# A change to a kernel

A Trainium2 kernel in raw Bass. Each change is traced through the code before it is run; then its result is given, and at the end why.

## The inputs

From the reference program:

~~~python
D_MODEL = 2048
BATCH = 1
SEQ = 512
DEPTH = 1
HEAD_DIM = 64
N_HEADS_A = 16
N_HEADS_B = 16
N_KV_B = 2
REP_B = N_HEADS_B // N_KV_B
D_A = N_HEADS_A * HEAD_DIM
D_B = N_HEADS_B * HEAD_DIM
D_KV_B = N_KV_B * HEAD_DIM
D_MIX = D_A + D_B
IN_COLS = 3 * D_A + D_B + 2 * D_KV_B
N_ALIBI = N_HEADS_A + N_HEADS_B
DILATED_CFG = ((128, 1), (512, 4), (2048, 16))
SWA_WINDOW = 128
BLK = 128
D_FF = -(-(8 * D_MODEL) // (3 * 256)) * 256
EPS = 1e-6
kernel_name = "hybrid_dilated_swa_sink_alibi"
_drawn_inputs = setup_inputs
def setup_inputs(seed: int = 0) -> dict:
    key = jax.random.key(seed)
    ks = jax.random.split(key, 12)
    f32 = jnp.float32
    x = jax.random.normal(ks[0], (BATCH, SEQ, D_MODEL), f32)
    attn_norm = 1.0 + 0.05 * jax.random.normal(ks[1], (DEPTH, D_MODEL), f32)
    w_in = jax.random.normal(ks[2], (DEPTH, D_MODEL, IN_COLS), f32) * D_MODEL ** -0.5
    sinks = 0.5 * jax.random.normal(ks[3], (DEPTH, N_HEADS_B), f32)
    out_norm_a = 1.0 + 0.05 * jax.random.normal(ks[4], (DEPTH, D_A), f32)
    out_norm_b = 1.0 + 0.05 * jax.random.normal(ks[5], (DEPTH, D_B), f32)
    w_out = jax.random.normal(ks[6], (DEPTH, D_MIX, D_MODEL), f32) * D_MIX ** -0.5
    ffn_norm = 1.0 + 0.05 * jax.random.normal(ks[7], (DEPTH, D_MODEL), f32)
    w_gate = jax.random.normal(ks[8], (DEPTH, D_MODEL, D_FF), f32) * D_MODEL ** -0.5
    w_up = jax.random.normal(ks[9], (DEPTH, D_MODEL, D_FF), f32) * D_MODEL ** -0.5
    w_down = jax.random.normal(ks[10], (DEPTH, D_FF, D_MODEL), f32) * D_FF ** -0.5
    final_norm = 1.0 + 0.05 * jax.random.normal(ks[11], (D_MODEL,), f32)
    return {"x": x, "attn_norm": attn_norm, "w_in": w_in, "sinks": sinks,
            "out_norm_a": out_norm_a, "out_norm_b": out_norm_b, "w_out": w_out,
            "ffn_norm": ffn_norm, "w_gate": w_gate, "w_up": w_up, "w_down": w_down,
            "final_norm": final_norm}
def setup_inputs(seed=0):
    import zlib
    import numpy as np
    out = dict(_drawn_inputs(seed))
    spreads = {}
    factors = {}
    for name, (base, spread) in spreads.items():
        noise = np.random.default_rng([zlib.crc32(name.encode()), seed]).standard_normal(out[name].shape)
        drawn = base * np.exp(spread * noise) if base else spread * noise
        out[name] = __import__('jax').numpy.asarray(drawn.astype(out[name].dtype))
    for name, factor in factors.items():
        out[name] = (out[name] * factor).astype(out[name].dtype)
    return out
~~~

## The kernel

This version passes the check below. Parts that the changes do not touch are left out, as marked.

~~~python
import numpy as np
import concourse.bass as bass
from concourse import mybir
from concourse.alu_op_type import AluOpType as ALU
ACT = mybir.ActivationFunctionType
AX_X = mybir.AxisListType.X
F32 = mybir.dt.float32
F32R = mybir.dt.float32r
BYTES = 4
P = 128
SEQ = 512
D = 2048
DH = 64
HEADS = 16
D_A = HEADS * DH
D_KV = 2 * DH
IN_COLS = 3 * D_A + D_A + 2 * D_KV
FF = 5632
EPS = 1e-6
NT = SEQ // P
KD = D // P
NC = D // SEQ
PAIRS = HEADS // 2
RING = 4
AHEAD = RING - 1
UNIT = 512
# ... lines 27 to 30 left out
U_PAIR = 8
U_OUT = U_PAIR + 16 * PAIRS
U_DOWN = U_OUT + 64
TILES = FF // P
# ... lines 35 to 47 left out
LOOP_G = 6
BANK_Q, BANK_K, BANK_V = 0, 1, 4
BANK_S = (2, 3)
BANK_PT, BANK_O = 5, 7
# ... lines 52 to 59 stand in the diff
BOTH, CROSS, OTHER, SPREAD = 0, 1, 2, 3
SPREAD_T = 27
S_A = [(3, 2, 0, 0, 512, 768), (2, 3, 0, 0, 384, 384), (0, 3, 384, 0, 128, 0), (1, 2, 0, 0, 256, 128)]
S_B = [(0, 2, 0, 0, 128, 0), (1, 2, 128, 0, 256, 128), (2, 3, 0, 128, 256, 384), (3, 3, 256, 256, 256, 640)]
E_A = {b: (e, k0) for b, _, _, k0, _, e in S_A}
E_B = {b: (e, k0) for b, _, _, k0, _, e in S_B}
PT_A = [[(0, (0, 1, 2, 3), 0)], [(1, (1, 2, 3), 0), (3, (3,), 384)], [(2, (2, 3), 0)]]
# ... lines 67 to 74 stand in the diff
        size = int(np.prod(shape[1:])) * BYTES
        t = nc.alloc_sbuf_tensor_at(name, shape, dt, offset=place)
        if at is None:
            spot[0] = place + (size + 31) // 32 * 32
        assert place + size <= nc.sbuf_usable_end, name
        ends[name] = place + size
        return t
    ends = {}
    ident = sb("ident", [P, P])
    ones = sb("ones", [P, P])
    gains = sb("gains", [P, 2 * KD + 2 * PAIRS])
# ... lines 86 to 90 left out
    sums = sb("sums", [P, NT, NC])
    total = sb("total", [P, NT])
    mean = sb("mean", [P, 8])
    inv = sb("inv", [P, 8])
# ... lines 95 to 98 left out
    raw = sb("raw", [P, RING, UNIT])
    w_hi = sb("w_hi", [P, RING, UNIT], F32R)
    w_lo = sb("w_lo", [P, RING, UNIT], F32R)
    place_x = spot[0]
    h_hi = sb("h_hi", [P, KD, SEQ], F32R)
    place_y = spot[0]
    h_lo = sb("h_lo", [P, KD, SEQ], F32R)
    place_o = spot[0]
    o_t = sb("o_t", [P, 2 * PAIRS, SEQ])
    place_g = spot[0]
    act_hi = sb("act_hi", [P, 4, SEQ], F32R)
# ... lines 110 to 116 stand in the diff
    k_both = {"A": [sb(f"kA_both{h}", [P, SEQ], F32R) for h in range(2)], "B": [sb("kB_both", [P, SEQ], F32R)] * 2}
# ... lines 118 to 123 stand in the diff
    bias = sb("bias", [P, SEQ])
    probs = [sb(f"probs{i}", [P, 10 * P]) for i in range(2)]
    pt_hi = sb("pt_hi", [P, 2, SEQ], F32R)
    pt_lo = sb("pt_lo", [P, 2, SEQ], F32R)
    squares = sb("squares", [P, SEQ])
# ... lines 129 to 134 stand in the diff
    T_SIZE, RAW_SIZE, S_SIZE = 14336, 9216, 7168
    place_t1 = place_x + 8192
    place_raw1, place_raw0 = place_t1 + T_SIZE, place_t1 + T_SIZE + RAW_SIZE
    place_s = place_raw0 + RAW_SIZE
# ... lines 139 to 166 left out
    g_fin = sb("g_fin", [P, D], at=place_att)
    o_fin = sb("o_fin", [P, NC, SEQ], at=place_att + 8192)
    last_hi = sb("last_hi", [P, 12, SEQ], F32R, at=place_att + 16384)
    last_lo = sb("last_lo", [P, 12, SEQ], F32R, at=place_att + 40960)
    bank = [nc.alloc_psum_tensor(f"bank{i}", [P, 512], F32) for i in range(8)]
    def sem(name):
# ... lines 173 to 185 stand in the diff
    kb_hi_done, kb_lo_done = sem("kb_hi_done"), sem("kb_lo_done")
    vt_ready, va_hi_done, va_lo_done = sem("vt_ready"), sem("va_hi_done"), sem("va_lo_done")
    vbt_ready, vb_all_done = sem("vbt_ready"), sem("vb_all_done")
    vb_hi_done, vb_lo_done, zero_done = sem("vb_hi_done"), sem("vb_lo_done"), sem("zero_done")
    k_rest_zero = sem("k_rest_zero")
    s_ready, bias_done, low_done, sunk = sem("s_ready"), sem("bias_done"), sem("low_done"), sem("sunk")
    exp_done, sink_done, den_done, inv_den_done = sem("exp_done"), sem("sink_done"), sem("den_done"), sem("inv_den_done")
    p_ready, pt_ready, pt_hi_done, pt_lo_done = sem("p_ready"), sem("pt_ready"), sem("pt_hi_done"), sem("pt_lo_done")
    pv_done, o_low_done, o_sq_done, o_taken, sq_added = sem("pv_done"), sem("o_low_done"), sem("o_sq_done"), sem("o_taken"), sem("sq_added")
    ssq_ready, act_hi_done, act_lo_done = sem("ssq_ready"), sem("act_hi_done"), sem("act_lo_done")
    grp_ready, grp_taken, y_done = sem("grp_ready"), sem("grp_taken"), sem("y_done")
    gs_done, silu_done, act_done = sem("gs_done"), sem("silu_done"), sem("act_done")
    x_spilled = [sem(f"x_spilled{n}") for n in range(NC)]
    x_back = [sem(f"x_back{n}") for n in range(NC)]
    s_raw_done, s_sum_done, s_hi_done, s_lo_done = sem("s_raw_done"), sem("s_sum_done"), sem("s_hi_done"), sem("s_lo_done")
    t_loaded = [sem(f"t_loaded{r}") for r in range(RING_T)]
    t_sum_done, t_hi_done, t_lo_done, t_used = sem("t_sum_done"), sem("t_hi_done"), sem("t_lo_done"), sem("t_used")
    crossed_done, post_done = sem("crossed_done"), sem("post_done")
    gu_stored = [sem(f"gu_stored{r}") for r in range(2)]
    gu_loaded = [sem(f"gu_loaded{k}") for k in range(CHUNK)]
    neg_gain_done, sign_done = sem("neg_gain_done"), sem("sign_done")
# ... lines 207 to 225 stand in the diff
        if n == 0:
            return w_hi[:, k, :], w_lo[:, k, :]
        return last_hi[:, 4 * n + k - 4, :], last_lo[:, 4 * n + k - 4, :]
    def mix_act(k):
# ... lines 230 to 243 left out
    def double_loads(r, g, d):
        for dst, w in ((t_raw[r][:, 0:2, :, :], w_gate2), (t_raw[r][:, 7:9, :, :], w_up2)):
            yield (dst.rearrange("p j q c -> p (j q) c"),
                   w[512 * d:512 * (d + 1), bass.ds(g * P, P)].rearrange("(k p) c -> p k c", p=P))
    @block.sync
    def _(sp):
# ... lines 250 to 273 stand in the diff
                    load(U_OUT // 4 + 4 * g + n, k, w_out2[bass.ds(g * 512 + P * k, P), 512 * n:512 * (n + 1)])
        for n in range(NC):
            for k in range(8):
                load((U_OUT + 32 + 8 * n + k) // 4, k % 4, w_out2[D_A + P * k:D_A + P * (k + 1), 512 * n:512 * (n + 1)])
        def load_double(i, j):
# ... lines 279 to 281 left out
            sp.wait_ge(t_lo_done, 24 * i + j - 2)
            for dst, src in loads:
                sp.dma_start(dst, src).then_inc(t_loaded[r], 16)
        def store_gu(i, gj):
            dst = gu_mid[bass.ds(LOOP_G * i + gj, 1), :, :].rearrange("o p c -> p (o c)")
# ... lines 287 to 289 left out
        for dst, src in double_loads(2, 0, 2):
# ... lines 291 to 298 left out
        def load_gu(i, k):
            src = gu_mid[bass.ds(8 * i + k, 1), :, :].rearrange("o p c -> p (o c)")
# ... lines 301 to 347 left out
        for t in range(NT - 1):
            sp.wait_ge(scaled, t + 1)
            sp.dma_start(out2[P * t:P * (t + 1), :], x_res[:, t, :]).then_inc(stored, 16)
        sp.wait_ge(scaled, NT)
        sp.dma_start(out2[P * (NT - 1):SEQ, 0:D // 2], x_res[:, NT - 1, 0:D // 2]).then_inc(stored, 16)
        sp.wait_ge(stored, 16 * (NT + 1))
    @block.tensor
    def _(pe):
        def three(out_ap, st_hi, st_lo, mv_hi, mv_lo, start, stop):
# ... lines 357 to 369 stand in the diff
                b = mix_bank(n, q)
                for t in range(NT):
                    mm = nc.tensor.transpose(b[:, P * t:P * (t + 1)], x_mix[n][:, t, P * q:P * (q + 1)], ident[:, :])
                mm.then_inc(xt_ready, 1)
        def spread_r(wide, count, b):
            pe.wait_ge(wide_done, count)
            for t in range(NT):
                mm = nc.tensor.matmul(bank[b][:, P * t:P * (t + 1)], wide[:, t, :], ident[:, :], start=True, stop=True)
            mm.then_inc(rbc_ready, 1)
        def tall_unit(u4, j, b, hh, hl):
            pe.wait_ge(w_lo_done, 4 * u4 + j + 1)
            for k in range(4):
# ... lines 382 to 387 stand in the diff
            nc.tensor.matmul(b[:, :], ah[:, ts], w_hi[:, slot, :], start=first, stop=False, skip_group_check=True)
            nc.tensor.matmul(b[:, :], ah[:, ts], w_lo[:, slot, :], start=False, stop=False, skip_group_check=True)
            return nc.tensor.matmul(b[:, :], al[:, ts], w_hi[:, slot, :], start=False, stop=last, skip_group_check=True)
        def out_unit(g, s):
            n, k = s // 4, s % 4
            pe.wait_ge(w_lo_done, U_OUT + 16 * g + s + 1)
            if n == 0:
                pe.wait_ge(act_lo_done, 4 * g + k + 1)
            for t in range(NT):
# ... lines 397 to 400 left out
                mm = wide_products(t, bank[BANK_G[t]], act_hi[:, k, :], act_lo[:, k, :], k, k, k == 0, k == 3)
# ... lines 402 to 404 left out
        def mix_unit(n, k):
# ... lines 406 to 409 left out
            for t in range(NT):
# ... lines 411 to 414 left out
                mm = wide_products(t, mix_bank(n, t), ah, al, k, k % 4, k == 0, k == 7)
# ... lines 416 to 486 left out
        def attend(s, a, kv):
# ... lines 488 to 547 left out
                weigh_v(a, 2, 1)
                turn_p(a, 3, 1)
            if s == 15:
                weigh_v(a, 3, 0)
# ... lines 552 to 560 stand in the diff
                for j in range(4):
# ... lines 562 to 599 stand in the diff
        with pe.Fori(5, PAIRS) as p:
            pair(p, p - 1, 1)
        for g in range(2):
            for s in range(16):
# ... lines 604 to 606 left out
                if g == 1 and s == 2:
                    pe.wait_ge(sq_added, 2 * PAIRS)
                    pe.wait_ge(pt_lo_done, ROUNDS * PAIRS)
                    for i, kind in enumerate("AB"):
                        for t in range(NT):
                            mm = nc.tensor.matmul(bank[BANK_PT][:, 4 * i + t:4 * i + t + 1],
# ... lines 613 to 639 left out
        for m, (t, n) in enumerate(LAST):
# ... lines 641 to 643 left out
            for k in range(4):
# ... lines 645 to 648 left out
                for mi, ti in todo:
# ... lines 650 to 655 left out
                    mm = three(b[:, :], down_hi[:, k, ts], down_lo[:, k, ts], wh, wl, k == 0, k == 3)
                    if k == 3:
                        mm.then_inc(last_ready, 1)
    @block.scalar
    def _(act):
        def split(u4, s, wait_slot=True):
            act.wait_ge(raw_loaded[s], 16 * (u4 + 1))
            if wait_slot:
# ... lines 664 to 671 stand in the diff
                if before + 4 * n + t > 0:
                    act.wait_ge(sq_done, before + 4 * n + t)
                nc.scalar.activation(out_ap, src[:, t, :], ACT.Square,
                                     accum_out=sums[:, t, n:n + 1]).then_inc(sq_done, 1)
        def q_high(kind, src, count, done):
            act.wait_ge(acc_taken, count)
            for h in range(2):
                own = slice(DH * h, DH * (h + 1))
                nc.scalar.activation(q_both[kind][h][own, :], src[own, :], ACT.Copy).then_inc(done, 1)
        def k_high(count, swap):
            act.wait_ge(acc_taken, count)
            for h in range(2):
                own, to = slice(DH * h, DH * (h + 1)), 1 - h if swap else h
                nc.scalar.activation(k_both["A"][h][DH * to:DH * (to + 1), :], proj[1][own, :],
                                     ACT.Copy).then_inc(ka_hi_done, 1)
        def exps(a, h, blocks, i0):
            kind = HEAD[h][0]
            if i0 == 0 and not (isinstance(a, int) and a == 0 and h < 2):
                act.wait_ge(pt_ready, ROUNDS * a + (-2, 0, 3, 6)[h])
            for i, (b, bk, c0, _, keys, e) in enumerate(blocks):
# ... lines 692 to 695 left out
                col = slice(4 * h + b, 4 * h + b + 1)
# ... lines 697 to 738 left out
        def attend(s, a):
            if s == 0 and not (isinstance(a, int) and a == 0):
                o_lower(a - 1, 3)
            if s == 1 and not (isinstance(a, int) and a == 0):
                o_square(a - 1, 1)
            if s == 1:
                exps(a, 0, S_A[:3], 0)
            if s == 2:
                exps(a, 0, S_A[3:], 3)
            if s == 3:
                act.wait_ge(vt_ready, a + 1)
                nc.scalar.activation(v_both["A"][:, :, 0:4:3, :], bank[BANK_O][:, :].rearrange("p (t h d) -> p t h d", h=2, d=DH),
                                     ACT.Copy).then_inc(va_hi_done, 1)
            if s == 4:
                exps(a, 1, S_A[:3], 0)
            if s == 5:
                pt_high(a, 0, 0)
                exps(a, 1, S_A[3:], 3)
            if s == 6:
                pt_high(a, 0, 1)
            if s == 7:
                pt_high(a, 0, 2)
                exps(a, 2, S_B, 0)
            if s == 8:
                o_lower(a, 0)
            if s in (9, 10, 11):
                pt_high(a, 1, s - 9)
            if s == 11:
                exps(a, 3, S_B, 0)
            if s == 12:
                o_lower(a, 1)
                pt_high(a, 2, 0)
            if s == 13:
                o_square(a, 0)
                pt_high(a, 2, 1)
            if s == 15:
                o_lower(a, 2)
            if s in (14, 15):
                pt_high(a, 3, s - 14)
# ... lines 778 to 816 stand in the diff
        kv_high(1)
        with act.Fori(5, PAIRS) as p:
            pair(p, p - 1)
        def act_high(g, k):
# ... lines 821 to 823 left out
            dst = act_hi if g < 3 else act2_hi
            nc.scalar.activation(dst[:, k, :], o_t[:, 4 * g + k, :], ACT.Copy,
                                 scale=gains[:, G_OUT + 4 * g + k:G_OUT + 4 * g + k + 1]).then_inc(act_hi_done, 1)
        def s_high(j):
            act.wait_ge(s_sum_done, 3 * (j + 1))
            nc.scalar.activation(s_hi[j][:, :, :].rearrange("p a c -> p (a c)"),
                                 s_raws[j == 5][:, 2:9, :].rearrange("p a c -> p (a c)"), ACT.Copy).then_inc(s_hi_done, 1)
# ... lines 831 to 837 stand in the diff
            elif j > 0:
                act.wait_ge(s_lo_done, j)
            g0, g1 = (gains[:, G_FFN + i:G_FFN + i + 1] for i in (k, k + 2))
            top, low = mix_bank(n, q), mix_bank(n, q + 2)
            for slot, b, half, g in ((8, top, 0, g0), (7, top, 1, g0), (1, low, 0, g1), (0, low, 1, g1),
                                     (2, low, 1, neg_gain[:, k + 2:k + 3])):
                nc.scalar.activation(s_raws[j == 5][:, slot, :], b[:, HALF * half:HALF * (half + 1)], ACT.Copy, scale=g).then_inc(s_raw_done, 1)
        def spill_mix(n):
            act.wait_ge(grp_taken, 4 * (G_MIX + n) + 4)
            act.dma_start(x_mid[:, 512 * n:512 * (n + 1)].rearrange("(t p) c -> p t c", p=P), x_mix[n][:, :, :]).then_inc(x_spilled[n], 16)
# ... lines 848 to 884 left out
        for n in range(NC):
            for k in range(8):
# ... lines 887 to 902 left out
                    s_gained(2 * n - 1)
                if n == 3 and k == 3:
                    for i in range(3):
# ... lines 906 to 912 stand in the diff
                if k == 5:
                    s_high(2 * n - 1)
        t_high(0, 0)
        t_high(0, 1)
        spill_mix(NC - 1)
        act.wait_ge(w_used, U_DOWN)
# ... lines 919 to 928 left out
        def six_groups(i):
            for j in range(8, 32):
                first = isinstance(i, int) and i == 0
# ... lines 932 to 987 left out
        def squares_of(m0, count):
            for m in range(m0, m0 + count):
# ... lines 990 to 992 left out
                nc.scalar.activation(junk[:, :], x_res[:, t, 512 * n:512 * (n + 1)], ACT.Square,
                                     accum_out=sums[:, t, n:n + 1]).then_inc(sq_done, 1)
# ... lines 995 to 1003 left out
        act.wait_ge(inv_done, 7)
        act.wait_ge(gained, NC)
        nc.scalar.activation(x_res[:, NT - 1, D // 2:D], o_fin[:, 2:4, :].rearrange("p a c -> p (a c)"), ACT.Copy,
                             scale=inv[:, NT - 1:NT]).then_inc(scaled_act, 1)
        act.wait_ge(scaled_act, 1)
        act.dma_start(out2[P * (NT - 1):SEQ, D // 2:D], x_res[:, NT - 1, D // 2:D]).then_inc(stored, 16)
    @block.vector
    def _(dve):
        def split(u4, s):
            dve.wait_ge(w_hi_done, 4 * u4 + s + 1)
# ... lines 1014 to 1020 stand in the diff
            nc.vector.tensor_tensor(dst, src, hi.bitcast(F32), ALU.subtract).then_inc(done, 1)
        def q_low(kind, src, q, count, done):
            dve.wait_ge(q, count)
            for h in range(2):
                own, other = slice(DH * h, DH * (h + 1)), slice(DH * (1 - h), DH * (2 - h))
                b = q_both[kind][h]
# ... lines 1027 to 1033 stand in the diff
            for t in range(NT):
                ins = nc.vector.tensor_scalar(wide[:, t, :], ones[:, :], scale[:, t:t + 1], None, ALU.mult)
            ins.then_inc(wide_done, 1)
        def take(dst, b, factor, used):
            dve.wait_ge(w_used, used)
            nc.vector.scalar_tensor_tensor(dst, bank[b][:, :], factor, r_bc[:, :], ALU.mult, ALU.mult).then_inc(acc_taken, 1)
        def set_bias(a, h):
            kind, odd, _ = HEAD[h]
            col = slope[:, bass.ds((0 if kind == "A" else HEADS) + 2 * a + odd, 1)]
# ... lines 1043 to 1046 left out
        def lows(a, h, blocks, i0):
            kind = HEAD[h][0]
# ... lines 1049 to 1080 left out
        def kv_low(kv):
            own, other = slice(DH * kv, DH * (kv + 1)), slice(DH * (1 - kv), DH * (2 - kv))
            low_half(k_lo["B"][kv][own, :], kb_all[own, :], k_both["B"][0][own, :], kb_hi_done, 2 * kv + 2, kb_lo_done)
            dve.wait_ge(kb_lo_done, 2 * kv + 1)
            nc.vector.tensor_copy(k_lo["B"][1 - kv][other, :], k_lo["B"][kv][own, :].bitcast(F32)).then_inc(kb_lo_done, 1)
            for h in range(2):
                low_half(v_both["B"][:, :, 1 + h, :], vb_all[:, :, own], v_both["B"][:, :, 3 * h, :], vb_hi_done, 2 * kv + h + 1, vb_lo_done)
        def attend(s, a):
            if s == 0:
                if not (isinstance(a, int) and a == 0):
                    take_o(a - 1, 3)
                set_bias(a, 0)
            if s == 1:
                lows(a, 0, S_A[:3], 0)
            if s == 2:
                lows(a, 0, S_A[3:], 3)
            if s == 3:
                denominators(a, 0)
                low_half(v_both["A"][:, :, 1:3, :], bank[BANK_O][:, :].rearrange("p (t h d) -> p t h d", h=2, d=DH),
                         v_both["A"][:, :, 0:4:3, :], va_hi_done, a + 1, va_lo_done)
                set_bias(a, 1)
            if s == 4:
                lows(a, 1, S_A[:3], 0)
            if s == 5:
                pt_low(a, 0, 0)
                lows(a, 1, S_A[3:], 3)
            if s == 6:
                denominators(a, 1)
                pt_low(a, 0, 1)
                set_bias(a, 2)
            if s == 7:
                pt_low(a, 0, 2)
                lows(a, 2, S_B, 0)
            if s == 8:
                take_o(a, 0)
                denominators(a, 2)
            if s in (9, 10, 11):
                pt_low(a, 1, s - 9)
            if s == 9:
                set_bias(a, 3)
            if s == 10:
                lows(a, 3, S_B, 0)
            if s == 12:
                denominators(a, 3)
                take_o(a, 1)
                pt_low(a, 2, 0)
            if s == 13:
                pt_low(a, 2, 1)
            if s == 15:
# ... lines 1130 to 1206 stand in the diff
        kv_low(1)
        with dve.Fori(5, PAIRS) as p:
            pair(p, p - 1)
        def act_low(g, k):
            dst, hi = (act_lo, act_hi) if g < 3 else (act2_lo, act2_hi)
            dve.wait_ge(act_hi_done, 4 * g + k + 1)
            nc.vector.scalar_tensor_tensor(dst[:, k, :], o_t[:, 4 * g + k, :],
                                           gains[:, G_OUT + 4 * g + k:G_OUT + 4 * g + k + 1],
                                           hi[:, k, :].bitcast(F32), ALU.mult, ALU.subtract).then_inc(act_lo_done, 1)
# ... lines 1216 to 1492 left out
        def attend(a):
            if not (isinstance(a, int) and a == 0):
                add_squares(a - 1, 1)
            scale_rows(a, 0)
            scale_rows(a, 1)
            scale_rows(a, 2)
            scale_rows(a, 3)
            add_squares(a, 0)
        nc.gpsimd.memset(ones[:, :], 1.0).then_inc(ones_done, 1)
        nc.gpsimd.memset(half[:, :], -0.5).then_inc(ones_done, 1)
        for kind in "AB":
# ... lines 1504 to 1516 left out
def constants():
# ... lines 1518 to 1520 left out
    dist = np.where(times > 0, d, BIG).astype(np.float32)
    lnm = np.log(np.maximum(times, 1).astype(np.float64)).astype(np.float32)
    e = i + P - np.arange(2 * P)[None, :]
    band = np.where((e >= 0) & (e < WINDOW), e, BIG).astype(np.float32)
    idx = np.arange(2 * HEADS, dtype=np.float64)
    s = np.exp2(-8.0 * (idx + 1.0) / (2 * HEADS)).astype(np.float32)
# ... lines 1527 to 1540 stand in the diff
        args[name] = nc.dram_tensor(f"in_{name}", a.shape, mybir.dt.from_np(a.dtype), kind="ExternalInput").ap()
    args["x_mid"] = nc.dram_tensor("x_mid", (SEQ, D), F32, kind="Internal").ap()
    args["gu_mid"] = nc.dram_tensor("gu_mid", (TILES, P, 2 * SEQ), F32, kind="Internal").ap()
    args["out"] = nc.dram_tensor("out_x", (1, SEQ, D), F32, kind="ExternalOutput").ap()
    build(nc, **args)
    r = run_bass_kernel_spmd(nc, [arrays], core_ids=[0])
    return r.results[0]["out_x"]
~~~

## The check

Each version is built for the chip and then run in the instruction-level simulator with its race detector on. The run must end, and the outputs must be finite and agree with the reference within bounds. A version can fail by a data race, a semaphore race, a deadlock, NaN or inf, wrong values, a read of memory that it has not written, or a refusal by the build. The simulator fills memory that was never written with NaN and refuses most reads of bytes that still belong to an earlier tile.

## Change 1, to the kernel above

~~~diff
--- before.py
+++ after.py
@@ -52,8 +52,15 @@
 BANK_G = (0, 4, 6, 1)
 BANK_X = (2, 3, 5, 7)
 BANK_SET = (BANK_G, BANK_X)
-START_SPLITS = ([(0, 0), (0, 1)], [(0, 2)], [(0, 3), (1, 0)], [(1, 1)])
-FIRST_SQ = 4 * (NC - 1)
+X_PARTS = ((0, 1), (1, 2), (2, 4), (4, 6), (6, 8), (8, 12), (12, 16))
+X_ORDER = ("x0", "w0", "x1", "x2", "w1", "x3", "w2", "x4", "w3", "x5", "w4", "x6", "w5", "w6", "w7")
+HEAD_START = (("h", 0), ("w", 0), ("h", 1), ("h", 2), ("h", 3), ("w", 1), ("h", 4), ("h", 5), ("w", 2), ("h", 6), ("h", 7),
+              ("w", 3), ("h", 8), ("h", 9), ("w", 4), ("h", 10), ("h", 11), ("w", 5), ("h", 12), ("h", 13), ("w", 6), ("h", 14),
+              ("h", 15), ("w", 7), ("w", 8), ("w", 9), ("w", 10))
+CB_KB, CB_VB = 32, 33
+BANK_KB, BANK_VB = 2, 3
+WARM = 12
+FIRST_SQ = NT
 LAST = [(t, n) for n in range(NC) for t in (0, 1)] + [(t, n) for t in (2, 3) for n in range(NC)]
 LAST_BANK = (0, 4, 6, 1, 2, 3, 5, 7)
 PRODUCTS = [(1, 6, 0, 0), (4, 0, 0, 1), (0, 4, 1, 0), (6, 3, 1, 1), (2, 5, 2, 0), (3, 1, 2, 1), (5, 2, 3, 0)]
@@ -67,8 +74,7 @@
 PT_B = [[(0, (0, 1), 0), (1, (1, 2), 256)], [(2, (2, 3), 0), (3, (3,), 256)]]
 ROUNDS = 10
 HEAD = [("A", 0, 0), ("A", 1, 3), ("B", 0, 6), ("B", 1, 8)]
-def build(nc, x, attn_norm, w_in, sinks, out_norm_a, out_norm_b, w_out, ffn_norm,
-          w_gate, w_up, w_down, final_norm, c_dist, c_lnm, c_band, c_slope, c_ident, x_mid, gu_mid, out):
+def build(nc, x, x_turned, gain_cols, w_in, sinks, w_out, w_gate, w_up, w_down, final_norm, c_dist, c_lnm, c_band, c_slope, c_ident, x_mid, gu_mid, out):
     spot = [(nc.sbuf_base + 63) // 64 * 64]
     def sb(name, shape, dt=F32, at=None):
         place = spot[0] if at is None else at
@@ -110,7 +116,7 @@
     act_lo = sb("act_lo", [P, 4, SEQ], F32R)
     kb_all = sb("kb_all", [P, SEQ], at=place_g)
     vb_all = sb("vb_all", [P, NT, P], at=place_g + 2048)
-    x_first = sb("x_first", [P, NT, D], at=place_o)
+    x_first = sb("x_first", [P, KD, SEQ], at=place_o)
     place_att = spot[0]
     proj = [sb(f"proj{i}", [P, SEQ]) for i in range(2)]
     q_both = {g: [sb(f"q{g}_both{h}", [P, SEQ], F32R) for h in range(2)] for g in "AB"}
@@ -118,6 +124,7 @@
     k_lo = {g: [sb(f"k{g}_lo{h}", [P, SEQ], F32R) for h in range(2)] for g in "AB"}
     v_both = {g: sb(f"v{g}_both", [P, NT, 4, DH], F32R) for g in "AB"}
     o_low = sb("o_low", [P, SEQ])
+    places_row = (place_g + 4096, ends["proj1"], ends["kB_lo1"])
     dist = sb("dist", [P, SEQ])
     lnm = sb("lnm", [P, SEQ])
     band = sb("band", [P, 2 * P], at=place_w)
@@ -129,6 +136,7 @@
     sq_sum = {"A": sb("sq_a", [P, SEQ]), "B": sb("sq_b", [P, SEQ])}
     r_bc = sb("r_bc", [P, SEQ])
     low = sb("low", [P, 16])
+    x_row = [sb(f"x_row{t}", [P, D], at=at) for t, at in enumerate((*places_row, ends["probs1"]))]
     den = sb("den", [P, 16])
     inv_den = sb("inv_den", [P, 16])
     sink_exp = sb("sink_exp", [P, 8])
@@ -173,13 +181,14 @@
         return nc.alloc_semaphore(name)
     raw_loaded = [sem(f"raw_loaded{i}") for i in range(RING)]
     w_hi_done, w_lo_done, w_used = sem("w_hi_done"), sem("w_lo_done"), sem("w_used")
-    x_loaded = [sem(f"x_loaded{i}") for i in range(2 * NC)]
+    x_loaded = [sem(f"x_loaded{i}") for i in range(len(X_PARTS))]
+    row_loaded = [sem(f"row_loaded{t}") for t in range(NT)]
     x_again = [sem(f"x_again{i}") for i in range(NC)]
     consts_loaded, ident_loaded, ones_done, gains_loaded = sem("consts_loaded"), sem("ident_loaded"), sem("ones_done"), sem("gains_loaded")
     xt_ready, xt_hi_done, xt_lo_done = sem("xt_ready"), sem("xt_hi_done"), sem("xt_lo_done")
-    sq_done, sq_last_done, total_done, mean_done, inv_done = sem("sq_done"), sem("sq_last_done"), sem("total_done"), sem("mean_done"), sem("inv_done")
+    sq_done, total_done, mean_done, inv_done = sem("sq_done"), sem("total_done"), sem("mean_done"), sem("inv_done")
     wide_done, rbc_ready, rbc_done = sem("wide_done"), sem("rbc_ready"), sem("rbc_done")
-    acc_taken, gains_turned, gains_done = sem("acc_taken"), sem("gains_turned"), sem("gains_done")
+    acc_taken = sem("acc_taken")
     qa_hi_done, qa_lo_done = sem("qa_hi_done"), sem("qa_lo_done")
     ka_hi_done, ka_lo_done = sem("ka_hi_done"), sem("ka_lo_done")
     qb_hi_done, qb_lo_done = sem("qb_hi_done"), sem("qb_lo_done")
@@ -207,19 +216,18 @@
     neg_done, gfin_loaded = sem("neg_done"), sem("gfin_loaded")
     scaled, stored = sem("scaled"), sem("stored")
     last_ready, gained, scaled_act = sem("last_ready"), sem("gained"), sem("scaled_act")
-    w_in2, w_out2 = w_in[0], w_out[0]
+    w_out2 = w_out[0]
     w_gate2, w_up2, w_down2 = w_gate[0], w_up[0], w_down[0]
     x2, out2 = x[0], out[0]
-    gain_rows = probs[0]
     G_ATTN, G_FFN, G_OUT = 0, KD, 2 * KD
     block = nc.Block()
     block.__enter__()
     def col_in(kind, p):
-        return {"q": 0, "k": D_A, "v": 2 * D_A, "qb": 3 * D_A}[kind] + p * P
+        return {"q": 0, "k": PAIRS, "v": 2 * PAIRS, "qb": 3 * PAIRS}[kind] + p
     def ahead(v4, s):
         return (v4, AHEAD) if s == 0 else (v4 + 1, s - 1)
-    def x_bank(k):
-        return bank[BANK_X[k % 4]]
+    def x_part(k):
+        return next(i for i, (k0, k1) in enumerate(X_PARTS) if k0 <= k < k1)
     def mix_bank(n, q):
         return bank[BANK_SET[n % 2][q]]
     def last_weights(n, k):
@@ -250,24 +258,21 @@
         def load(u4, s, src, first=False):
             if not first:
                 sp.wait_ge(w_lo_done, 4 * u4 - 3 + s)
-            dst = raw[:, s, :]
-            if len(src.shape) == 3:
-                dst = dst.rearrange("p (k c) -> p k c", c=P)
-            sp.dma_start(dst, src).then_inc(raw_loaded[s], 16)
-        def tall(w, j, col):
-            return w[512 * j:512 * (j + 1), bass.ds(col, P)].rearrange("(k p) c -> p k c", p=P)
-        sp.dma_start(ident[:, :], c_ident).then_inc(ident_loaded, 16)
-        for n in range(2 * NC):
-            cols = slice(256 * n, 256 * (n + 1))
-            sp.dma_start(x_first[:, :, cols], x2[:, cols].rearrange("(t p) c -> p t c", p=P)).then_inc(x_loaded[n], 16)
-            if n % 2:
-                load(0, n // 2, tall(w_in2, n // 2, 4 * D_A), first=True)
-        for j in range(4):
-            load(1, j, tall(w_in2, j, 4 * D_A + D_KV))
+            sp.dma_start(raw[:, s, :], src).then_inc(raw_loaded[s], 16)
+        def tall(cb, j):
+            return w_in[bass.ds(cb, 1), j, :, :].rearrange("o p c -> (o p) c")
+        for what in X_ORDER:
+            m = int(what[1:])
+            if what[0] == "x":
+                k0, k1 = X_PARTS[m]
+                sp.dma_start(x_first[:, k0:k1, :],
+                             x_turned[P * k0:P * k1, :].rearrange("(k p) c -> p k c", p=P)).then_inc(x_loaded[m], 16)
+            else:
+                load(m // 4, m % 4, tall((CB_KB, CB_VB)[m % 2], m // 2), first=m < 4)
         with sp.Fori(0, PAIRS) as p:
             for c, kind in enumerate(("q", "k", "v", "qb")):
                 for j in range(4):
-                    load(U_PAIR // 4 + 4 * p + c, j, tall(w_in2, j, col_in(kind, p)))
+                    load(U_PAIR // 4 + 4 * p + c, j, tall(col_in(kind, p), j))
         with sp.Fori(0, 2) as g:
             for n in range(NC):
                 for k in range(4):
@@ -357,13 +362,6 @@
             nc.tensor.matmul(out_ap, st_hi, mv_hi, start=start, stop=False, skip_group_check=True)
             nc.tensor.matmul(out_ap, st_hi, mv_lo, start=False, stop=False, skip_group_check=True)
             return nc.tensor.matmul(out_ap, st_lo, mv_hi, start=False, stop=stop, skip_group_check=True)
-        def turn_x(k):
-            if k >= 4:
-                pe.wait_ge(xt_lo_done, k - 3)
-            b = x_bank(k)
-            for t in range(NT):
-                mm = nc.tensor.transpose(b[:, P * t:P * (t + 1)], x_first[:, t, P * k:P * (k + 1)], ident[:, :])
-            mm.then_inc(xt_ready, 1)
         def turn_mix(n):
             pe.wait_ge(grp_taken, 4 * (G_MIX + n) + 4)
             for q in range(NT):
@@ -382,6 +380,16 @@
                 ws = slice(P * k, P * (k + 1))
                 mm = three(bank[b][:, :], w_hi[:, j, ws], w_lo[:, j, ws], hh[:, 4 * j + k, :], hl[:, 4 * j + k, :],
                            j == 0 and k == 0, j == 3 and k == 3)
+            mm.then_inc(w_used, 1)
+        def first_unit(m):
+            j = m // 2
+            pe.wait_ge(w_lo_done, m + 1)
+            for k in range(4):
+                ws = slice(P * k, P * (k + 1))
+                if m % 2 == 0:
+                    pe.wait_ge(xt_lo_done, 4 * j + k + 1)
+                mm = three(bank[(BANK_KB, BANK_VB)[m % 2]][:, :], w_hi[:, m % 4, ws], w_lo[:, m % 4, ws],
+                           h_hi[:, 4 * j + k, :], h_lo[:, 4 * j + k, :], j == 0 and k == 0, j == 3 and k == 3)
             mm.then_inc(w_used, 1)
         def wide_products(t, b, ah, al, k, slot, first, last):
             ts = slice(P * t, P * (t + 1))
@@ -552,9 +560,9 @@
                 weigh_v(a, 3, 1)
         def pair(p, a, kv):
             for c, b in enumerate((BANK_Q, BANK_K, BANK_V, BANK_K)):
-                if c == 0:
-                    pe.wait_ge(acc_taken, 1 if a is None else 4 * p - 1)
-                if c in (1, 3):
+                if c == 0 and a is not None:
+                    pe.wait_ge(acc_taken, 4 * p - 1)
+                if c == 3 or c == 1 and a is not None:
                     pe.wait_ge(acc_taken, 4 * p + c + 1)
                 if c == 2 and a is not None:
                     pe.wait_ge(acc_taken, 4 * p + 1)
@@ -562,38 +570,18 @@
                     tall_unit(U_PAIR // 4 + 4 * p + c, j, b, h_hi, h_lo)
                     if a is not None:
                         attend(4 * c + j, a, kv)
-                    if a is None and c == 0 and j == 1:
+                    if a is None and c == 1 and j == 2:
+                        pe.wait_ge(ident_loaded, 16)
+                        spread_r(squares[:, :].rearrange("p (t c) -> p t c", c=P), 1, BANK_PT)
+                    if a is None and c == 2 and j == 0:
                         pe.wait_ge(acc_taken, 2)
                         turn_v().then_inc(vbt_ready, 1)
-                    if a is None and c == 3 and j == 2:
-                        pe.wait_ge(gains_loaded, 16 * 4)
-                        n = KD + 2 * PAIRS
-                        nc.tensor.transpose(bank[BANK_PT][:, 0:n], gain_rows[0:n, P:2 * P], ident[0:n, 0:n]).then_inc(gains_turned, 1)
-        pe.wait_ge(ident_loaded, 16)
-        for k in range(8):
-            if k % 2 == 0:
-                pe.wait_ge(x_loaded[k // 2], 16)
-            turn_x(k)
-            if k == 1:
-                pe.wait_ge(gains_loaded, 16)
-                nc.tensor.transpose(bank[BANK_Q][:, 0:KD], gain_rows[0:KD, 0:P],
-                                    ident[0:KD, 0:KD]).then_inc(gains_turned, 1)
-        pe.wait_ge(gains_done, 1)
-        for s in range(8):
-            if s < 4:
-                pe.wait_ge(xt_lo_done, 4 * s + 4)
-            tall_unit(s // 4, s % 4, (BANK_Q, BANK_K)[s // 4], h_hi, h_lo)
-            if s < 2:
-                for k in range(8 + 4 * s, 12 + 4 * s):
-                    if k % 2 == 0:
-                        pe.wait_ge(x_loaded[k // 2], 16)
-                    turn_x(k)
-            if s == 6:
-                pe.wait_ge(xt_lo_done, KD)
-                spread_r(squares[:, :].rearrange("p (t c) -> p t c", c=P), 1, BANK_PT)
-        pe.wait_ge(rbc_done, 1)
+        pe.wait_ge(ones_done, 1)
+        for _ in range(WARM):
+            nc.tensor.matmul(bank[BANK_O][:, 0:P], ones[:, :], ones[:, :], start=True, stop=True)
+        for m in range(8):
+            first_unit(m)
         pair(0, None, 0)
-        pe.wait_ge(gains_done, 2)
         pair(1, 0, 0)
         with pe.Fori(2, 5) as p:
             pair(p, p - 1, 0)
@@ -664,8 +652,8 @@
                 act.wait_ge(w_used, 4 * u4 + s - 3)
             nc.scalar.activation(w_hi[:, s, :], raw[:, s, :], ACT.Copy).then_inc(w_hi_done, 1)
         def x_high(k):
-            act.wait_ge(xt_ready, k + 1)
-            nc.scalar.activation(h_hi[:, k, :], x_bank(k)[:, :], ACT.Copy,
+            act.wait_ge(x_loaded[x_part(k)], 16)
+            nc.scalar.activation(h_hi[:, k, :], x_first[:, k, :], ACT.Copy,
                                  scale=gains[:, G_ATTN + k:G_ATTN + k + 1]).then_inc(xt_hi_done, 1)
         def x_square(src, n, out_ap, before):
             for t in range(NT):
@@ -778,39 +766,41 @@
         def pair(p, a):
             for s in range(16):
                 split(*ahead(U_PAIR // 4 + 4 * p + s // 4, s % 4))
-                if a is not None:
-                    attend(s, a)
-                if s == 1 and a is not None:
+                attend(s, a)
+                if s == 1:
                     q_high("B", proj[1], 4 * p + 2, qb_hi_done)
                 if s == 5:
-                    if a is not None:
-                        act.wait_ge(s_ready, 16 * a + 8)
+                    act.wait_ge(s_ready, 16 * a + 8)
                     q_high("A", proj[0], 4 * p + 3, qa_hi_done)
                 if s in (9, 10):
                     k_high(4 * p + 4, s == 10)
-                if s == 2 and a is None:
+        def pair_0():
+            for s in range(16):
+                split(*ahead(U_PAIR // 4 + s // 4, s % 4))
+                if s < NT:
+                    act.wait_ge(row_loaded[s], 16)
+                    nc.scalar.activation(x_row[s][:, :], x_row[s][:, :], ACT.Square, accum_out=sums[:, s, 0:1]).then_inc(sq_done, 1)
+                if s == 10:
                     kv_high(0)
-        act.dma_start(gain_rows[0:KD, 0:P], attn_norm[0, :].rearrange("(k p) -> k p", p=P)).then_inc(gains_loaded, 16)
-        act.wait_ge(gains_done, 1)
-        for n in range(NC):
-            for k in range(4 * n, 4 * n + 4):
-                x_high(k)
-            for u4, slot in START_SPLITS[n]:
-                split(u4, slot, wait_slot=u4 > 0)
-            act.wait_ge(x_loaded[2 * n], 16)
-            act.wait_ge(x_loaded[2 * n + 1], 16)
-            for m in ((), (0,), (), (1,))[n]:
-                x_square(x_first[:, :, SEQ * m:SEQ * (m + 1)], m, probs[1][:, 0:512], 0)
+                if s == 11:
+                    q_high("A", proj[0], 3, qa_hi_done)
+                if s in (13, 14):
+                    k_high(4, s == 14)
+        act.dma_start(gains[:, :], gain_cols).then_inc(gains_loaded, 16)
+        act.dma_start(ident[:, :], c_ident).then_inc(ident_loaded, 16)
+        act.wait_ge(gains_loaded, 16)
+        for what, m in HEAD_START:
+            if what == "w":
+                split(m // 4, m % 4, wait_slot=m >= 4)
+            else:
+                x_high(m)
+            if (what, m) == ("h", 11):
+                for t in range(NT):
+                    act.dma_start(x_row[t][:, :], x2[P * t:P * (t + 1), :]).then_inc(row_loaded[t], 16)
         for dst, src in ((dist, c_dist), (lnm, c_lnm), (band, c_band), (slope, c_slope), (sink, sinks[0, :].partition_broadcast(P))):
             act.dma_start(dst[:, :], src).then_inc(consts_loaded, 16)
-        for src, r0, n in ((ffn_norm, 0, KD), (out_norm_a, KD, PAIRS), (out_norm_b, KD + PAIRS, PAIRS)):
-            act.dma_start(gain_rows[r0:r0 + n, P:2 * P], src[0, :].rearrange("(k p) -> k p", p=P)).then_inc(gains_loaded, 16)
-        for s in range(3, 8):
-            split(*ahead(s // 4, s % 4))
-            if s == 3:
-                x_square(x_first[:, :, 2 * SEQ:3 * SEQ], 2, probs[1][:, 0:512], 0)
+        pair_0()
         act.wait_ge(consts_loaded, 16 * 5)
-        pair(0, None)
         pair(1, 0)
         with act.Fori(2, 5) as p:
             pair(p, p - 1)
@@ -831,7 +821,7 @@
         def s_gained(j):
             n, q = j // 2, j % 2
             k = 4 * n + q
-            act.wait_ge(xt_ready, KD + k + 3)
+            act.wait_ge(xt_ready, k + 3)
             if j == 5:
                 act.wait_ge(x_spilled[0], 16)
                 act.wait_ge(x_spilled[1], 16)
@@ -906,7 +896,7 @@
                         act.wait_ge(x_spilled[i], 16)
                     act.wait_ge(y_done, 16)
                     act.wait_ge(sq_done, FIRST_SQ + 12)
-                    act.wait_ge(xt_ready, KD + 12)
+                    act.wait_ge(xt_ready, 12)
                     for r in range(2):
                         for dst, src in double_loads(r, 0, r):
                             act.dma_start(dst, src).then_inc(t_loaded[r], 16)
@@ -1014,7 +1004,7 @@
             nc.vector.tensor_tensor(w_lo[:, s, :], raw[:, s, :], w_hi[:, s, :].bitcast(F32), ALU.subtract).then_inc(w_lo_done, 1)
         def x_low(k):
             dve.wait_ge(xt_hi_done, k + 1)
-            nc.vector.scalar_tensor_tensor(h_lo[:, k, :], x_bank(k)[:, :], gains[:, G_ATTN + k:G_ATTN + k + 1],
+            nc.vector.scalar_tensor_tensor(h_lo[:, k, :], x_first[:, k, :], gains[:, G_ATTN + k:G_ATTN + k + 1],
                                            h_hi[:, k, :].bitcast(F32), ALU.mult, ALU.subtract).then_inc(xt_lo_done, 1)
         def low_half(dst, src, hi, q, count, done):
             dve.wait_ge(q, count)
@@ -1027,7 +1017,7 @@
                 nc.vector.tensor_tensor(b[other, :], src[own, :], b[own, :].bitcast(F32), ALU.subtract).then_inc(done, 1)
         def row_means(count):
             dve.wait_ge(sq_done, FIRST_SQ + 16 * (count - 1))
-            nc.vector.tensor_reduce(total[:, :], sums[:, :, :], AX_X, ALU.add).then_inc(total_done, 1)
+            nc.vector.tensor_reduce(total[:, :], sums[:, :, 0:1 if count == 1 else NC], AX_X, ALU.add).then_inc(total_done, 1)
             dve.wait_ge(total_done, count)
             nc.vector.tensor_scalar(mean[:, 0:NT], total[:, :], 1.0 / D, EPS, ALU.mult, ALU.add).then_inc(mean_done, 1)
         def widen_r(wide, scale):
@@ -1130,77 +1120,76 @@
                 take_o(a, 2)
             if s in (14, 15):
                 pt_low(a, 3, s - 14)
+        def k_lower(p):
+            for h in range(2):
+                own = slice(DH * h, DH * (h + 1))
+                low_half(k_lo["A"][h][own, :], proj[1][own, :], k_both["A"][h][own, :], ka_hi_done,
+                         4 * p + h + 1, ka_lo_done)
         def pair(p, a):
             u = U_PAIR + 16 * p
             for s in range(16):
                 split(*ahead(U_PAIR // 4 + 4 * p + s // 4, s % 4))
-                if s == 0 and a is not None:
+                if s == 0:
                     dve.wait_ge(ka_hi_done, 4 * p)
                     dve.wait_ge(ka_lo_done, 2 * p)
                     take(proj[1][:, :], BANK_K, -0.125, u)
-                if s == 0 and a is None:
-                    take(proj[0][:, :], BANK_K, 1.0, u)
                 if s == 8:
                     take(proj[1][:, :], BANK_K, 1.0, u + 8)
-                if a is not None:
-                    attend(s, a)
-                if s == 1 and a is not None:
+                attend(s, a)
+                if s == 1:
                     q_low("B", proj[1], qb_hi_done, 2 * p, qb_lo_done)
-                if s == 2 and a is None:
-                    kv_low(0)
                 if s == 4:
-                    if a is None:
-                        dve.wait_ge(vbt_ready, 1)
-                    else:
-                        dve.wait_ge(vt_ready, p)
+                    dve.wait_ge(vt_ready, p)
                     take(proj[0][:, :], BANK_Q, -0.125, u + 4)
                 if s == 6:
                     q_low("A", proj[0], qa_hi_done, 2 * (p + 1), qa_lo_done)
                 if s == 9:
-                    for h in range(2):
-                        own = slice(DH * h, DH * (h + 1))
-                        low_half(k_lo["A"][h][own, :], proj[1][own, :], k_both["A"][h][own, :], ka_hi_done,
-                                 4 * p + h + 1, ka_lo_done)
+                    k_lower(p)
                 if s == 12:
                     take(proj[0][:, :], BANK_V, 1.0, u + 12)
-                if s == 15 and a is None:
-                    dve.wait_ge(gains_turned, 2)
-                    nc.vector.tensor_copy(gains[:, KD:2 * KD + 2 * PAIRS], bank[BANK_PT][:, 0:KD + 2 * PAIRS]).then_inc(gains_done, 1)
-                    dve.wait_ge(gains_done, 2)
+        def pair_0():
+            for s in range(16):
+                split(*ahead(U_PAIR // 4 + s // 4, s % 4))
+                if s == 4:
+                    row_means(1)
+                if s == 5:
+                    dve.wait_ge(ones_done, 2)
+                    dve.wait_ge(inv_done, 1)
+                    widen_r(squares[:, :].rearrange("p (t c) -> p t c", c=P), inv)
+                if s == 7:
+                    dve.wait_ge(rbc_ready, 1)
+                    nc.vector.tensor_copy(r_bc[:, :], bank[BANK_PT][:, :]).then_inc(rbc_done, 1)
+                    dve.wait_ge(rbc_done, 1)
+                    take(kb_all[:, :], BANK_KB, 1.0, 7)
+                    take(proj[0][:, :], BANK_VB, 1.0, 8)
+                if s == 10:
+                    dve.wait_ge(vbt_ready, 1)
+                    take(proj[0][:, :], BANK_Q, -0.125, U_PAIR + 4)
+                if s == 11:
+                    take(proj[1][:, :], BANK_K, 1.0, U_PAIR + 8)
+                if s == 12:
+                    kv_low(0)
+                    q_low("A", proj[0], qa_hi_done, 2, qa_lo_done)
+                if s == 13:
+                    dve.wait_ge(qa_lo_done, 2)
+                    take(proj[0][:, :], BANK_V, 1.0, U_PAIR + 12)
+                if s == 15:
+                    k_lower(0)
                     nc.vector.tensor_scalar(neg_gain[:, :], gains[:, G_FFN:G_FFN + KD], -1.0, None, ALU.mult).then_inc(neg_gain_done, 1)
         for kind in "AB":
             for h in range(2):
                 rest = slice(DH * (1 - h), DH * (2 - h))
                 nc.vector.memset(k_lo[kind][h][rest, :].bitcast(F32), 0.0).then_inc(k_rest_zero, 1)
-        dve.wait_ge(gains_turned, 1)
-        nc.vector.tensor_copy(gains[:, 0:KD], bank[BANK_Q][:, 0:KD]).then_inc(gains_done, 1)
-        dve.wait_ge(gains_done, 1)
-        for n in range(NC):
-            for k in range(4 * n, 4 * n + 4):
-                x_low(k)
-            for u4, slot in START_SPLITS[n]:
-                split(u4, slot)
-        for t in range(NT):
-            row = x_first[:, t, SEQ * (NC - 1):D]
-            nc.vector.tensor_tensor_reduce(probs[1][:, SEQ:2 * SEQ], row, row, 1.0, 0.0, ALU.mult, ALU.add,
-                                           sums[:, t, NC - 1:NC]).then_inc(sq_last_done, 1)
-            dve.wait_ge(sq_last_done, t + 1)
-        split(1, 2)
-        dve.wait_ge(ones_done, 2)
-        row_means(1)
-        dve.wait_ge(inv_done, 1)
-        widen_r(squares[:, :].rearrange("p (t c) -> p t c", c=P), inv)
-        for s in range(4, 8):
-            split(*ahead(1, s % 4))
-            if s == 7:
-                dve.wait_ge(rbc_ready, 1)
-                nc.vector.tensor_copy(r_bc[:, :], bank[BANK_PT][:, :]).then_inc(rbc_done, 1)
-                dve.wait_ge(rbc_done, 1)
-                take(kb_all[:, :], BANK_Q, 1.0, 4)
+        dve.wait_ge(gains_loaded, 16)
+        for what, m in HEAD_START:
+            if what == "w":
+                split(m // 4, m % 4)
+            else:
+                x_low(m)
+        pair_0()
         dve.wait_ge(consts_loaded, 16 * 5)
         nc.vector.tensor_scalar(neg_sink[:, :], sink[:, :], -1.0, None, ALU.mult).then_inc(neg_done, 1)
         dve.wait_ge(neg_done, 1)
-        pair(0, None)
         pair(1, 0)
         with dve.Fori(2, 5) as p:
             pair(p, p - 1)
@@ -1527,14 +1516,20 @@
     slope = np.tile(np.concatenate([s[0::2], s[1::2]])[None, :], (P, 1)).astype(np.float32)
     return {"c_dist": dist, "c_lnm": lnm, "c_band": band, "c_slope": np.ascontiguousarray(slope),
             "c_ident": np.eye(P, dtype=np.float32)}
-INPUTS = ["x", "attn_norm", "w_in", "sinks", "out_norm_a", "out_norm_b", "w_out", "ffn_norm",
-          "w_gate", "w_up", "w_down", "final_norm"]
+INPUTS = ["x", "sinks", "w_out", "w_gate", "w_up", "w_down", "final_norm"]
+def laid_out(inputs):
+    x, w_in = np.asarray(inputs["x"]), np.asarray(inputs["w_in"])
+    cols = [np.asarray(inputs[name])[0].reshape(-1, P).T for name in ("attn_norm", "ffn_norm", "out_norm_a", "out_norm_b")]
+    w_in = w_in[0].reshape(4, 4, P, IN_COLS // P, P).transpose(3, 0, 2, 1, 4).reshape(IN_COLS // P, 4, P, 4 * P)
+    return {"x_turned": np.ascontiguousarray(x[0].T), "gain_cols": np.ascontiguousarray(np.concatenate(cols, axis=1)),
+            "w_in": np.ascontiguousarray(w_in)}
 def kernel(**inputs):
     import concourse.bacc as bacc
     from concourse.bass_utils import run_bass_kernel_spmd
     nc = bacc.Bacc("TRN2", target_bir_lowering=False, num_devices=1)
     arrays, args = {}, {}
     given = {name: np.ascontiguousarray(inputs[name]) for name in INPUTS}
+    given.update(laid_out(inputs))
     given.update(constants())
     for name, a in given.items():
         arrays[f"in_{name}"] = a
~~~

### Trace

1. Hunks in order.
- Constants: `X_PARTS`, `X_ORDER`, `HEAD_START`, `CB_KB, CB_VB`, banks 2 and 3 for kb and vb, `WARM`, `FIRST_SQ = NT` (was 12).
- Signature: `x_turned` and `gain_cols` enter; `w_in` becomes a laid-out array.
- SBUF: `x_first` is [P, 16, 512] at `place_o`; four `x_row` tiles of 8192 bytes overlay others.
- Semaphores: `x_loaded` 8 to 7, `row_loaded` adds 4; `sq_last_done`, `gains_turned` and `gains_done` go. The total is unchanged.
- Helpers: `col_in` counts blocks; `x_part` replaces `x_bank`.
- SP: new `load`, `tall` and head order.
- PE: `turn_x` goes; `first_unit` is new, `pair` waits change, warm matmuls write bank 7.
- ACT: `x_high` reads SBUF; `pair_0` and `HEAD_START` are new; `xt_ready` targets drop `KD`.
- DVE: `x_low`, `row_means`, `k_lower`, `pair_0`, head.
- Host: `laid_out`, `INPUTS`.

2. Host layout. `w_in[0].reshape(4, 4, P, 34, P)` has axes j, k, p, cb, c, and the transpose gives cb, j, p, k, c. IN_COLS = 4352 = 34*128. Element k*128+c of row p in chunk j is weight row 512j+128k+p, which is what `ws = slice(P * k, P * (k + 1))` against `4 * j + k` expects. Block 32 is column 4096 (the old `4 * D_A`), block 33 is 4224, and q, k, v, qb start at 0, 8, 16, 24. `gain_cols` is 16+16+8+8 = 48 columns in the order `G_ATTN`, `G_FFN`, `G_OUT`, equal to the tile width. `x_turned` is [2048, 512] and each part lands as p k c. Every name in `build` has an entry in `args`. The one-row `bass.ds(cb, 1)` folds a size-1 axis, as the `gu_mid` patterns also do. Layout and shapes agree.

3. Do the row tiles overlap something live? `x_first` takes 32768 bytes from `place_o`; `o_t` is 16*512*4 = 32768, so it stops at `place_g`. `kb_all` and `vb_all` fill `place_g`..+4096; row 0 takes +4096..+12288, inside `act_hi`/`act_lo` (16384). Row 1 starts at the end of `proj1` and covers the four `q_both` tiles (4*2048 = 8192). Row 2 starts after `kB_lo1` and covers both `v_both` tiles (2*4096). Row 3 starts after `probs1` and covers `pt_hi` and `pt_lo` (2*4096), stopping at `squares`. The DVE memsets in the head touch `k_lo` only, outside all four.

4. First overwrites of rows. ACT squares rows at s = 0..3 in place, one `sq_done` each. `q_high` at s = 11 waits `acc_taken` 3, which DVE gives after `row_means(1)` has waited `sq_done` 4. `v_both["B"]` is written in `kv_high(0)` at s = 10; its waits are left out, but its data comes from `turn_v`, behind `acc_taken` 2. `pt_hi` is first written in pair 1, behind the same chain. The rows are dead by then.

5. Weight ring in the head. SP: w4 waits `w_lo_done` 1, w5 2, w6 3, w7 4; x6 stands behind w4 only, which needs h0 and w0. ACT: w4 waits `w_used` 1, and unit 0 needs `w_lo_done` 1 and `xt_lo_done` 4; h0..h3 precede. w6 waits 3, unit 2 needs xt_lo 8 and w_lo 3; h7 and w2 precede. w8 waits 5, unit 4 needs 12; h11 and w4 precede. w10 waits 7, unit 6 needs 16; h15 precedes. `pair_0` starts with `ahead(2, 0)` = (2, 3), unit 11, just after w10; s = 15 gives (6, 2), unit 26, and pair 1 begins with 27. No unit is skipped.

6. Does `pair_0` deadlock? ACT at s waits `w_used` s+8, that is PE local unit s-1.
- s = 4: DVE `row_means(1)` needs four squares, done at ACT s = 3.
- s = 5: DVE widens. PE waits `wide_done` after local unit 6, whose weight was split at DVE s = 3.
- s = 7: ACT needs local unit 6, finished before the spread. DVE then meets `rbc_ready` 1 and takes kb (`w_used` 7, unit 6 is the last kb) and vb (`w_used` 8).
- PE after local unit 8 waits `acc_taken` 2 and turns v. DVE s = 10 needs ACT s = 10, thus local unit 9, then `vbt_ready`; it takes Q as 3.
- ACT s = 11 splits first, then waits 3. DVE s = 11 takes K as 4; PE c = 3 waits 4 before local unit 12. DVE s = 11 needs local unit 10 only.
- ACT s = 13 needs local unit 12, free since `acc_taken` 4.
The circle never closes.

7. Reuse of `proj[0]`. vb is read by PE until `vbt_ready`, then Q overwrites. Q is read by ACT (`qa_hi_done` 2, waited in `q_low`) and DVE; `dve.wait_ge(qa_lo_done, 2)` stands before V lands. V waits `w_used` 20, the end of local unit 11. For `proj[1]`, `k_high` gives `ka_hi_done` 4 and `k_lower` gives `ka_lo_done` 2; pair 1 waits both before its first take. `acc_taken` reaches 5 as before, so the later 4p+c+1 counts hold.

8. PSUM. kb and vb accumulate in banks 2 and 3, each group in its own bank with `start` on its first product. Q and K use banks 0 and 1, untouched before, so the dropped waits guard nothing. Scores reach banks 2 and 3 only in pair 1, after `acc_taken` 3. Warm matmuls write columns 0:128 of bank 7 from initialised `ones`; PE itself writes the bank next, and the Trainium skill's PSUM page says PSUM writes land in issue order. The spread in bank 5 is read before `acc_taken` 1, which replaces the removed `rbc_done` wait.

9. Could `ones_done` 1 be met by the `half` memset instead? The `ones` memset is issued first on the same engine. The GPSIMD page has an instruction complete only when all eight cores are done, each core taking instructions in turn, so the first cannot complete last. DVE waits 2 before it reads.

10. Statistics. `sums[:, :, 0:1]` is [P, 4, 1], reduced over X to [P, 4]; each column comes from a full row of 2048, divided by D. Column 0 is the only one read, and all four are written. `row_means(2)` waits 4+16 = 20. The squares of the first pass no longer share a junk output, so missing waits between them matter nothing.

11. Gains. ACT and DVE both wait `gains_loaded` 16 before reading; `neg_gain` reads FFN columns from the same DMA. `ident` moves to the ACT queue; PE waits 16 before its first use, the spread. `x_low` gets its data wait through `xt_hi_done`.

12. `xt_ready` now counts only `turn_mix`: for n, q the low bank needs 4n+q+3, which is `k + 3`; the double load waits 12 after n = 2. Left-out lines that might count `xt_ready` or `sq_done` with literals, and what `place_w` holds under `band`, cannot be seen.

13. Weighing. No printed fault was found. The riskiest access is the row DMAs into `q_both`, `v_both` and `pt_hi`/`pt_lo`; it is closed by `dve.wait_ge(sq_done, FIRST_SQ + 16 * (count - 1))` ahead of every take that releases those tiles. What remains is unseen counters. The forecast is a pass.

Verdict before the run: it passes the check (chance of passing: 84 in 100).

### Result

The version passed the check. It also gave the right result on a Trainium2 chip.

## Why change 1 passed

A near version failed with a data race:

~~~text
RaceCondition: Single-core race (core 0)
WRITE(proj0_74) without proper synchronization with prior op READ(proj0_74) which is DVE instruction #60, but this WRITE is only synchronized with DVE instructions through #56.
Prior Instruction I-15678 : DVE TensorTensor wait:S[qa_hi_done]>=2 out=[dt.float32r@qA_both0_76_set+32768:[[512, 64], [1, 512]]] in=[dt.float32@proj0_74_set:[[512, 64], [1, 512]], dt.float32@qA_both0_76_set:[[512, 64], [1, 512]]] op=AluOpType.subtract  update:S[qa_lo_done]++1
[cut]
~~~

From that version to this one:

~~~diff
--- before.py
+++ after.py
@@ -1172,4 +1172,5 @@
                     q_low("A", proj[0], qa_hi_done, 2, qa_lo_done)
                 if s == 13:
+                    dve.wait_ge(qa_lo_done, 2)
                     take(proj[0][:, :], BANK_V, 1.0, U_PAIR + 12)
                 if s == 15:
~~~

The tightest spot is in DVE's new `pair_0`. At s = 12, `q_low("A", proj[0], qa_hi_done, 2, qa_lo_done)` reads `proj[0]`, and at s = 13 `take(proj[0][:, :], BANK_V, 1.0, U_PAIR + 12)` overwrites it. Both are DVE instructions, but the Trainium skill's VectorE page says DRAIN does not make a same-engine read-after-write safe. For this write after a read, the rule comes from the message: the write must be synchronized with the prior read.

`dve.wait_ge(qa_lo_done, 2)` does that, since `q_low` gives one increment per half. Without it, the near version's message names this pair: READ(proj0_74) by the subtract that waits `qa_hi_done` >= 2 (#60), against a WRITE synchronized only through #56.

The take's own wait, `w_used` 20, means local unit 11 is done. That unit's weights were split at DVE s = 8, before `q_low`, so it cannot cover the read.

In the passing kernel's `pair`, `q_low` stood at s = 6 and the take at s = 12. The same count of 20 then depended on the s = 8 split, which came after the reads; from the code, that likely ordered them. Moving `q_low` to s = 12 lost that protection, and the explicit wait restores it.

The trace in hindsight. The forecast was right. Step 7 decided it: it names `dve.wait_ge(qa_lo_done, 2)` as what stands before V lands, and rightly puts `w_used` 20 at the end of local unit 11. It does not say why that count fails to cover the read. Step 13 ranked the row DMAs as the riskiest access instead; step 4 had closed those. 

Steps 4, 12 and 13 left open the waits in `kv_high`, unseen `xt_ready` and `sq_done` counts, and what `place_w` holds. The simulator's pass shows no fault there that the check can see; the separate chip run gave the right result. Step 8's "PE itself writes the bank next" rested on lines left out.

To carry over. When a change moves a read later in a software pipeline, recheck whether the counts that guard the next overwrite of that buffer still depend on work issued after the read. On DVE, issue order alone did not satisfy the race detector.
